# A change to a kernel

A Trainium2 kernel in Tile. Each change is traced through the code before it is run; then its result is given, and at the end why.

## The inputs

From the reference program:

~~~python
D_MODEL = 1024
BATCH = 1
SEQ = 512
DEPTH = 2
GRID_W = 64
CTX_LEN = 256
HEAD_DIM = 64
D_MIX = D_MODEL
RWKV_WIDTH = D_MIX // 4
RWKV_HEADS = RWKV_WIDTH // HEAD_DIM
RWKV_LORA_W = 64
RWKV_LORA_A = 64
RWKV_LORA_G = 128
RWKV_IN = 3 * RWKV_WIDTH + RWKV_LORA_W + RWKV_LORA_A + RWKV_LORA_G
RWKV_SPLITS = (RWKV_WIDTH, 2 * RWKV_WIDTH, 3 * RWKV_WIDTH, 3 * RWKV_WIDTH + RWKV_LORA_W, 3 * RWKV_WIDTH + RWKV_LORA_W + RWKV_LORA_A)
CONV_W = 3
GN_EPS = 64e-5
S5_WIDTH = D_MIX // 4
S5_CH = 16
S5_GROUPS = S5_WIDTH // S5_CH
S5_STATE = 64
ATT_WIDTH = D_MIX - RWKV_WIDTH - S5_WIDTH
ATT_HEADS = ATT_WIDTH // HEAD_DIM
ATT_KV_HEADS = 2
ATT_GQ = ATT_HEADS // ATT_KV_HEADS
WINDOW = 128
ATT_BLOCK = 128
ROPE_BASE = 10000.0
IN_SPLITS = (RWKV_IN, RWKV_IN + S5_WIDTH, RWKV_IN + S5_WIDTH + ATT_WIDTH, RWKV_IN + S5_WIDTH + ATT_WIDTH + ATT_KV_HEADS * HEAD_DIM)
D_IN = IN_SPLITS[-1] + ATT_KV_HEADS * HEAD_DIM
N_GROUPS = 4
EXPERTS_PER_GROUP = 8
TOP_K_EXPERT = 2
N_MOD = 6
~~~

The reference program's inputs, by name, type and shape:

~~~text
x: float32 [1, 512, 1024]
c: float32 [1, 1024]
ctx: float32 [1, 256, 1024]
c_ctx: float32 [1024]
w_mod: float32 [2, 1024, 6144]
b_mod: float32 [2, 6144]
w_in: float32 [2, 1024, 2048]
rwkv_conv: float32 [2, 3, 1024]
rwkv_w0: float32 [2, 2, 256]
rwkv_w2: float32 [2, 2, 64, 256]
rwkv_a0: float32 [2, 2, 256]
rwkv_a2: float32 [2, 2, 64, 256]
rwkv_g2: float32 [2, 128, 256]
rwkv_k_k: float32 [2, 256]
rwkv_k_a: float32 [2, 256]
rwkv_r_k: float32 [2, 4, 64]
rwkv_gn_w: float32 [2, 256]
rwkv_gn_b: float32 [2, 256]
s5_lam_re: float32 [2, 2, 16, 64]
s5_lam_im: float32 [2, 2, 16, 64]
s5_log_dt: float32 [2, 2, 16]
s5_b_re: float32 [2, 16, 64, 16]
s5_b_im: float32 [2, 16, 64, 16]
s5_c_re: float32 [2, 16, 16, 64]
s5_c_im: float32 [2, 16, 16, 64]
s5_d: float32 [2, 256]
s5_glu_w: float32 [2, 256, 256]
s5_glu_b: float32 [2, 256]
attn_sink: float32 [2, 8]
w_out: float32 [2, 1024, 1024]
ln1_g: float32 [2, 1024]
ln1_b: float32 [2, 1024]
ln2_g: float32 [2, 1024]
ln2_b: float32 [2, 1024]
router_group_w: float32 [2, 1024, 4]
router_group_b: float32 [2, 4]
router_expert_w: float32 [2, 1024, 32]
router_expert_b: float32 [2, 32]
expert_w_gate: float32 [2, 32, 1024, 512]
expert_w_up: float32 [2, 32, 1024, 512]
expert_w_down: float32 [2, 32, 512, 1024]
~~~

## The kernel

This version passes the check below. Parts that the changes do not touch are left out, as marked.

~~~python
import itertools
import math
from contextlib import ExitStack
import numpy as np
import concourse.bass as bass
import concourse.tile as tile
from concourse import mybir
from concourse.masks import make_identity
F32 = mybir.dt.float32
BF = mybir.dt.bfloat16
I32 = mybir.dt.int32
F32R = mybir.dt.float32r
AF = mybir.ActivationFunctionType
ALU = mybir.AluOpType
AX = mybir.AxisListType
PSUM = bass.MemoryType.PSUM
ET = mybir.EngineType
D = 1024
CT, LT = 256, 512
T = CT + LT
# ... lines 21 to 36 left out
    def bank(self):
        return self.ps.tile([128, 512], F32, name='b_' + self.stream[0], tag='b_' + self.stream[0], bufs=self.stream[1])
# ... lines 39 to 64 left out
def mod_c(k):
# ... lines 66 to 77 left out
    nc.vector.tensor_reduce(k.sel, pm.rearrange("p g s -> p s g"), axis=AX.X, op=ALU.add)
    k.cols = []
    for l in range(2):
        bc = k.cp.tile([128, 16], F32, name='bmc%d' % l)
        nc.scalar.dma_start(bc, k.a['b_mod'][l, 0:2048].rearrange("(j p) -> p j", p=128))
        k.cols.append((k.cp.tile([128, 2, 8, 2], F32, name='cols%d' % l), bc))
def mod_unit(k, l, mp, c0, n, bufs=2):
# ... lines 85 to 97 left out
    nc.scalar.copy(r, p)
# ... lines 99 to 112 left out
def x_turn(k, xr, i, x):
    for h in range(2):
# ... lines 115 to 117 left out
        (k.nc.vector.tensor_copy if h else k.nc.scalar.copy)(xr[:, 4 * h:4 * h + 4, 128 * i:128 * i + 128], p.rearrange("p (k t) -> p k t", k=4))
def x_split(k, l, xT, xr, kk):
    nc = k.nc
    cols = k.cols[l][0]
    for q, c in ((1, slice(0, CT)), (0, slice(CT, T))):
        if kk % 4 == 3:
            nc.vector.tensor_scalar(xr[:, kk, c], xr[:, kk, c], cols[:, 1, kk, q:q + 1], cols[:, 0, kk, q:q + 1], op0=ALU.mult, op1=ALU.add)
        else:
            nc.scalar.activation(xr[:, kk, c], xr[:, kk, c], AF.Identity, bias=cols[:, 0, kk, q:q + 1], scale=cols[:, 1, kk, q:q + 1])
    (nc.scalar.copy if kk % 4 == 3 else nc.vector.tensor_copy)(xT[0][:, kk], xr[:, kk])
    (nc.gpsimd if kk % 2 else nc.vector).tensor_tensor(xT[1][:, kk], xr[:, kk], xT[0][:, kk].bitcast(F32), op=ALU.subtract)
def ln_rows(k, l):
    gb = k.cp.tile([128, 2, 8], F32, name='lnc')
    for j, n in enumerate(('ln2_g', 'ln2_b')):
# ... lines 132 to 134 left out
    V = k.nc.vector
# ... lines 136 to 142 left out
def x_tile(k, l, P, xT, i, x, cols):
    nc = k.nc
    q = 1 if i < 2 else 0
    c = slice(128 * i, 128 * i + 128)
# ... lines 147 to 149 left out
    def rest():
        ts = [P.tile([128, 4, 128], F32, name='xm', bufs=2) for _ in ps]
        for kk in range(8):
# ... lines 153 to 155 left out
            else:
                nc.scalar.activation(t, p, AF.Identity, bias=cols[:, 0, kk, q:q + 1], scale=cols[:, 1, kk, q:q + 1])
        for h, t in enumerate(ts):
            g = slice(4 * h, 4 * h + 4)
            nc.scalar.copy(xT[0][:, g, c], t)
            nc.gpsimd.tensor_tensor(xT[1][:, g, c], t, xT[0][:, g, c].bitcast(F32), op=ALU.subtract)
    return rest
def win(k, l, pp, at, load=False):
    nc = k.nc
    if (l, at) not in k.win:
# ... lines 166 to 169 left out
    if len(w) == 1 and not load:
        r = w[0]
        w[:] = [pp.tile([128, 8, 256], F32R, name='win%d' % q, bufs=2) for q in range(2)]
        nc.scalar.copy(w[0], r)
        (nc.gpsimd if at in (1, 3) else nc.vector).tensor_tensor(w[1], r, w[0].bitcast(F32), op=ALU.subtract)
    return w
def proj(k, l, pp, xT, sink, tiles, segs=SEGS):
    nc = k.nc
    skip = () if l == 0 else (0, 1, 7, 10, 11, 12, 13)
    for m in tiles:
        wt = win(k, l, pp, m // 2)
        j = m % 2
        for c0, n in segs:
# ... lines 183 to 185 left out
            for kk in range(8):
                for q, (u, v) in enumerate(((0, 0), (0, 1), (1, 0))):
# ... lines 188 to 191 left out
def rwkv_consts(k):
    nc, c = k.nc, k.cp
    k.cum, k.msk = [], []
    for d in range(2):
# ... lines 196 to 200 left out
        k.cum.append(m)
        s = c.tile([128, 2, 64], F32, name='msk%d' % d)
        st = ALU.is_gt if d == 0 else ALU.is_lt
        for h in range(2):
            r = slice(64 * h, 64 * h + 64)
            nc.vector.tensor_scalar(s[r, 0, :], k.jp[r, r], 0.0, None, op0=st)
            nc.vector.tensor_scalar(s[r, 1, :], k.jp[r, r], 0.0, None, op0=op)
        k.msk.append(s)
# ... lines 209 to 216 left out
def rwkv_weights(k, l, rp, fp):
    nc, a = k.nc, k.a
    wa = fp.tile([128, 2, 2, 256], F32, name='wa2')
    for j, n in enumerate(('w2', 'a2')):
        r, z = slice(64 * j, 64 * j + 64), slice(64 - 64 * j, 128 - 64 * j)
# ... lines 222 to 240 left out
def conv_sink(k, P, cv, cvd, m, c0, p, n):
    nc = k.nc
    o = P.tile([128, 512], F32, name='cvs', bufs=2)
    nc.scalar.activation(o[:, :n], p[:, :n], AF.Copy, scale=cv[:, m, 1:2])
# ... lines 245 to 250 left out
def rwkv(k, l, st, cvd, Y, ys, streams, fill):
    nc, tc = k.nc, k.tc
    emit_ctx = l == 0
    P = k.pool('rwA', st)
    sS, sF = ExitStack(), ExitStack()
    Q = k.pool('rwS', sS, side='right')
    Fp = k.pool('rwF', sF)
    Rp = None
    pb, wa, g2 = rwkv_weights(k, l, P, Fp)
    V, G, A = nc.vector, nc.gpsimd, nc.scalar
    rec = k.dram('rec%d' % l, [12, 2, 128, 1024])
    sca = k.dram('sca%d' % l, [12, 8, 128, 64])
    atd = k.dram('atd%d' % l, [12, 128, 2, 256])
    def sigmoid(t):
        A.activation(t, t, AF.Tanh, scale=0.5)
        V.tensor_scalar(t, t, 0.5, 0.5, op0=ALU.mult, op1=ALU.add)
    GM, VT, GL = {}, {}, {}
    SB = 3
    FS, GS = streams
    bon, Ytm = {}, {}
    inv_o = k.dram('inv_out', [96, 64, 64])
    inv_t = k.dram('inv_t', [96, 32, 32])
    batches = (((0, 1, 2), (1, 0, 5)), ((3, 4, 5), (4, 3, 2)))
# ... lines 274 to 284 stand in the diff
        Cv = Fp.tile([128, 8, 128], F32, name='cvt', bufs=3)
        m0, m1 = (0, 8) if out else (2, 7)
        k.load = nc.sync.dma_start(Cv[:, m0:m1, :], cvd[i, :, m0:m1, :])
        A.activation(Cv[0:64, 6, :], Cv[0:64, 6, :], AF.Tanh)
        if out:
            GL[i] = P.tile([128, 128], F32, name='gl%d' % i)
            A.activation(GL[i], Cv[:, 7, :], AF.Tanh, scale=0.5)
            V.tensor_scalar(GL[i], GL[i], 0.5, 0.5, op0=ALU.mult, op1=ALU.add)
        p = k.bank()
        nc.tensor.matmul(p, Cv[:, 6, :], wa[:, 0].rearrange("r d n -> r (d n)"), start=True, stop=True)
        sg = Fp.tile([128, 512], F32, name='sg', bufs=2)
        V.tensor_tensor(sg, p, pb['w0'], op=ALU.add)
        sigmoid(sg)
        p = k.bank()
        nc.tensor.matmul(p, Cv[:, 6, :], wa[:, 1].rearrange("r d n -> r (d n)"), start=True, stop=True)
        av = Fp.tile([128, 2, 256], F32, name='av', bufs=3)
        V.tensor_tensor(av.rearrange("p d n -> p (d n)"), p, pb['a0'], op=ALU.add)
        sigmoid(av)
        rk = Fp.tile([128, 512], F32, name='rk', bufs=2)
        p = k.bank()
        for m in range(m0, 4):
            tr(k, p[:, m * 128:m * 128 + 128], Cv[:, m, :])
        o = slice(128 * m0, 512)
        A.copy(rk[:, o], p[:, o])
# ... lines 309 to 313 left out
        A.copy(VT[i], p[:, 0:256])
        kk = Fp.tile([128, 256], F32, name='kk', bufs=2)
        sq = Fp.tile([128, 256], F32, name='sq', bufs=1)
        G.tensor_tensor(kk, kt, pb['k_k'], op=ALU.mult)
        G.tensor_tensor(sq, kk, kk, op=ALU.mult)
        ss = Fp.tile([128, 4], F32, name='ss', bufs=2)
        V.tensor_reduce(ss, sq.rearrange("p (h n) -> p h n", h=4), axis=AX.X, op=ALU.add)
# ... lines 321 to 332 left out
        A.activation(gc, pg[:, 0:8], AF.Exp)
# ... lines 334 to 336 left out
        kd = Fp.tile([128, 2, 256], F32, name='kd', bufs=3)
# ... lines 338 to 340 left out
        at = Fp.tile([128, 2, 256], F32, name='e1', bufs=3)
        e2 = Fp.tile([128, 2, 256], F32, name='e2')
        V.scalar_tensor_tensor(at, sg.rearrange("p (d n) -> p d n", d=2), EM05, cm, op0=ALU.mult, op1=ALU.add)
        A.activation(at, at, AF.Exp)
        A.activation(e2, cm, AF.Exp, scale=-1.0)
        rh = None
        if out:
            rh = Fp.tile([128, 2, 256], F32, name='e3', bufs=3)
            A.activation(rh, cm, AF.Exp)
        V.tensor_tensor(at, at, kk[:, None, :].to_broadcast([128, 2, 256]), op=ALU.mult)
        if out:
            ks = Fp.tile([128, 256], F32, name='ks', tag='sq', bufs=1)
# ... lines 353 to 356 left out
            V.tensor_reduce(bon[i], ks.rearrange("p (h n) -> p h n", h=4), axis=AX.X, op=ALU.add)
            V.tensor_tensor(rh, rh, r[:, None, :].to_broadcast([128, 2, 256]), op=ALU.mult)
        kh, bt = kd, av
        V.tensor_tensor(kh, kd, e2, op=ALU.mult)
        G.tensor_tensor(bt, av, e2, op=ALU.mult)
# ... lines 362 to 366 left out
            nc.sync.dma_start(atd[z, :, 0], at[:, d, :])
        F[i] = at, rh, bt, kh
    def back(i):
        out = emit_ctx or i >= 2
        k.stream = GS
        at, rh, bt, kh = F.pop(i)
        n = 2 if out else 1
        j = len(done) % 2
        done.append(i)
        vv = vz[j]
        nc.scalar.dma_start(vv[0:64], rec[slot[i, 0], :, 0:64, 256:512].rearrange("c t x -> t c x"))
        for d in range(2):
            z = slot[i, d]
            ar = Fp.tile([128, 2, 2, 2, 64], F32, name='ar', bufs=2)
            p = k.bank()
            for s, src in ((0, at), (1, rh))[0:n]:
                for q in range(2):
                    tr(k, p[:, 256 * s + q * 128:256 * s + q * 128 + 128], src[:, d, q * 128:q * 128 + 128])
                A.copy(ar[:, s].rearrange("p c q t -> p q c t"), p[:, 256 * s:256 * s + 256].rearrange("p (q c t) -> p q c t", q=2, c=2))
            if out:
                nc.scalar.dma_start(rec[z, :, :, 640:768].rearrange("c p x -> p c x"), ar[:, 1].rearrange("p c q t -> p c (q t)"))
            bk = bz[(2 * j + d) % 2]
            p = k.bank()
# ... lines 390 to 409 stand in the diff
            p = k.bank()
            for h in range(4):
                q, hp = divmod(h, 2)
                for cp in range(2):
                    nc.tensor.matmul(p[64 * cp:64 * cp + 64, 64 * h:64 * h + 64], sc[:, 0, cp, hp, q, :], vv[:, cp, 64 * h:64 * h + 64], start=True, stop=True)
            r1 = Fp.tile([128, 256], F32, name='r1', bufs=2)
            A.copy(r1, p[:, 0:256])
            nc.scalar.dma_start(atd[z, :, 1], r1)
    def dblk(ap, s0, q):
        return bass.AP(tensor=ap.tensor, offset=ap.offset + s0 * 4096 + 2080 * q, ap=[[4096, 24], [64, 32], [1, 32]])
    def inverse(b):
        R = 4
        Bm = Q.tile([112, 32, 32], F32, name='Bm')
        tm = Q.tile([112, 32, 32], F32, name='itm')
        Xl = Q.tile([112, R, 32], F32, name='Xl')
        Xh = Q.tile([112, 32 - R, 32], F32, name='Xh')
        tl = Q.tile([112, R, 32], F32, name='tl')
        G.memset(Bm, 0.0)
        V.memset(tm, 0.0)
        s0 = b * 48
        for q in range(2):
            for d, t, o in ((0, Bm, 24 * q), (1, tm, 64 + 24 * q)):
                src = bass.AP(tensor=sca.tensor, offset=sca.offset + (6 * b + 3 * d) * 65536 + (64 + 32 * q) * 64 + 32 * q,
# ... lines 433 to 448 left out
        for q in range(2):
            f, v = slice(24 * q, 24 * q + 24), slice(64 + 24 * q, 88 + 24 * q)
# ... lines 451 to 456 left out
    def solve(i, d):
# ... lines 458 to 463 left out
        at = Q.tile([128, 2, 256], F32, name='atl', bufs=SB)
        nc.scalar.dma_start(at, atd[z])
        x = Q.tile([128, 4, 64], F32, name='x', bufs=SB)
        for cp in range(2):
# ... lines 468 to 472 left out
        for cp in range(2):
# ... lines 474 to 477 left out
            A.copy(w[v:v + 32], p[v:v + 32, 0:128].rearrange("p (h t) -> p h t", h=4))
        p = k.bank()
        for cp in range(2):
# ... lines 481 to 485 left out
        own = [slice(0, 64), slice(64, 128)]
# ... lines 487 to 489 left out
        for cp in range(2):
            p = k.bank()
            for hq, h in heads:
                hp, q = divmod(hq, 2)
                nc.tensor.matmul(p[64 * hp:64 * hp + 64, 64 * q:64 * q + 64], at[own[cp], 0, 64 * h:64 * h + 64], x[own[cp], hq, :], start=True, stop=True)
            for hq, h in heads:
                nc.tensor.matmul(p[64:128, 256 + 64 * h:320 + 64 * h], x[own[cp], hq, :], at[own[cp], 1, 64 * h:64 * h + 64], start=True, stop=True)
            A.activation(xa[:, cp], p[:, 0:128], AF.Copy, scale=-1.0)
# ... lines 498 to 501 left out
    S = [None, None]
    seen = set()
    def step(n, d):
        c = chain[d][n]
        i, cp = divmod(c, 2)
        lo = slice(64, 128)
        emit = emit_ctx or i >= 2
        S0 = S[d]
        R = Rp.tile([128, 1024], F32, name='rec%d' % d, bufs=3)
# ... lines 511 to 521 left out
        if n < 11:
            k.stream = (FS, GS)[d]
            p3 = k.bank()
            for h in (0, 2, 1, 3) if d else (1, 3, 0, 2):
                q, hp = divmod(h, 2)
                nc.tensor.matmul(p3[64 * hp:64 * hp + 64, 64 * q:64 * q + 64], kb[:, 64 * h:64 * h + 64], vu[:, 64 * h:64 * h + 64],
# ... lines 528 to 531 left out
            pv = p3[:, 0:128].rearrange("p (q v) -> p q v", q=2)
            if n:
                V.tensor_tensor(t, pv, S0[1], op=ALU.add)
            else:
                V.tensor_copy(t, pv)
# ... lines 537 to 544 left out
        if emit:
            late.append((n, d, i, cp, R, S0))
    late = []
    def output(n, d, i, cp, R, S0):
        own = slice(64 * cp, 64 * cp + 64)
        vu, rf = R[:, 256:512], R[:, 640:768]
        sc = R[:, 768:1024].rearrange("p (h t) -> p h t", h=4)
        k.stream = (FS, GS)[d]
        p4 = k.bank()
        if n:
            for q in range(2):
                nc.tensor.matmul(p4[own, 128 * q:128 * q + 128], rf[:, 64 * q:64 * q + 64], S0[0][:, q].rearrange("p h v -> p (h v)"),
                                 start=q == 0, stop=False, skip_group_check=True)
        for h in range(4):
            q, hp = divmod(h, 2)
            nc.tensor.matmul(p4[own, 64 * h:64 * h + 64], sc[:, 2 * hp + q, :], vu[:, 64 * h:64 * h + 64],
                             start=not n and h == 0, stop=True, skip_group_check=True)
# ... lines 562 to 564 left out
        if (i, cp) in seen:
            V.tensor_tensor(y[own], p4[own, 0:256], y[own], op=ALU.add)
        else:
            A.copy(y[own], p4[own, 0:256])
            seen.add((i, cp))
    def finish(tiles):
# ... lines 571 to 575 left out
        for j, i in enumerate(tiles):
            y = Ytm[i]
            V.tensor_reduce(mv[:, j], h4(y), axis=AX.X, op=ALU.add)
            V.tensor_scalar(mv[:, j], mv[:, j], 1.0 / 64, None, op0=ALU.mult)
            V.tensor_tensor(h4(y), h4(y), mv[:, j, :, None].to_broadcast([128, 4, 64]), op=ALU.subtract)
            s2 = Rp.tile([128, 256], F32, name='sq', bufs=1)
            G.tensor_tensor(s2, y, y, op=ALU.mult)
            V.tensor_reduce(vv[:, j], h4(s2), axis=AX.X, op=ALU.add)
# ... lines 584 to 586 left out
        for j, i in enumerate(tiles):
# ... lines 588 to 591 left out
            s2 = Rp.tile([128, 256], F32, name='sq', bufs=1)
            V.tensor_tensor(h4(s2), h4(VT[i]), bon[i][:, :, None].to_broadcast([128, 4, 64]), op=ALU.mult)
            G.tensor_tensor(y, y, s2, op=ALU.add)
# ... lines 595 to 601 left out
            A.copy(ys[i], p[:, 0:256].rearrange("p (m t) -> p m t", m=2))
    groups = {3: (0, 1), 9: (3, 4), 11: (2, 5)}
    def outputs(n):
        while late:
# ... lines 606 to 608 left out
    def steps(ns):
        for n in ns:
# ... lines 611 to 613 left out
            while live:
# ... lines 615 to 624 left out
    for j, i in enumerate(ahead):
# ... lines 626 to 656 left out
def rope_tables():
# ... lines 658 to 660 left out
    ang = np.concatenate([(pos // 64).astype(f)[:, None] * inv, (pos % 64).astype(f)[:, None] * inv], axis=1)
    c, s = np.cos(ang).T, np.sin(ang).T
    return np.stack([np.concatenate([c, c, c, c]), np.concatenate([-s, s, -s, s])]).astype(f)
def attn_consts(k):
# ... lines 665 to 668 left out
    for n, op in (('bl', ALU.is_lt), ('br', ALU.is_gt)):
        m = c.tile([128, 128], BF, name=n)
        nc.vector.tensor_scalar(m, k.jp, 0.0, -1e30, op0=op, op1=ALU.mult)
        k.band.append(m)
def attention(k, l, P, qd, kvd, yd, done):
    nc = k.nc
    V, A, G = nc.vector, nc.scalar, nc.gpsimd
    emit_ctx = l == 0
    sink = P.tile([128, 8], F32, name='sink')
    nc.sync.dma_start(sink, row(k.a['attn_sink'][l]).to_broadcast([128, 8]))
    vt = P.tile([128, 6, 128], F32, name='vta')
    for q in range(0, 6, 3):
        vT = P.tile([128, 384], F32, name='vT', tag='qr', bufs=1)
        nc.sync.dma_start(vT, kvd[:, 1, 128 * q:128 * q + 384])
        p = k.bank()
        for j in range(3):
            tr(k, p[:, 128 * j:128 * j + 128], vT[:, j * 128:j * 128 + 128])
        A.copy(vt[:, q:q + 3, :], p[:, 0:384].rearrange("p (j t) -> p j t", j=3))
    def rope(xs, turned, i, n):
        rp = P.tile([128, 2, 128], F32, name='rope', bufs=1)
        nc.sync.dma_start(rp, k.a['rope'][:, :, 128 * i:128 * i + 128].rearrange("s p t -> p s t"))
        G.tensor_tensor(turned, turned, rp[:, 1:2, :].to_broadcast([128, n, 128]), op=ALU.mult)
# ... lines 691 to 701 stand in the diff
        for h in range(2):
# ... lines 703 to 709 stand in the diff
        if q >= 2:
            qr = P.tile([128, 4, 128], F32, name='qr', tag='qr', bufs=1)
            for h in range(2):
                for b in range(2):
                    r = 64 * h + 32 * b
                    nc.sync.dma_start(qr[r:r + 32], qd[q, 64 * h + 32 - 32 * b:64 * h + 64 - 32 * b])
            rope([(slice(0, 128), qb)], qr, q - 2, 4)
        return qb
    def scores(u):
        qb, keys, e, v = u['qb'], u['keys'], u['e'], u['v']
        nk = len(keys)
        w = min(128 * nk, 512)
# ... lines 722 to 737 stand in the diff
                    nc.tensor.matmul(aa[r][:, 128 * c:128 * c + 128], k.idb, k.band[m], start=False, stop=True, skip_group_check=True)
            V.tensor_reduce(mx[:, 0, r:r + 1], aa[r][:, 0:w], axis=AX.X, op=ALU.max)
        sm = P.tile([128, 4, 2], F32, name='sm', bufs=3)
        src = mx[:, 0]
        if b is not None:
            V.tensor_reduce(mx[:, 1], b[:, 0:256].rearrange("p (r t) -> p r t", r=2), axis=AX.X, op=ALU.max)
            V.tensor_tensor(mx[:, 0], mx[:, 0], mx[:, 1], op=ALU.max)
        sk = sink[:, 4 * v + 2 * e:4 * v + 2 * e + 2]
        V.scalar_tensor_tensor(sm[:, 0], src, 0.125, sk, op0=ALU.mult, op1=ALU.max)
        V.tensor_scalar(sm[:, 1], sm[:, 0], -1.0, None, op0=ALU.mult)
        G.tensor_tensor(sm[:, 3], sk, sm[:, 0], op=ALU.subtract)
        A.activation(sm[:, 3], sm[:, 3], AF.Exp)
        s2 = P.tile([128, 2, 2], F32, name='s2', bufs=3)
        pr = P.tile([128, 2, 640], F32, name='pr', bufs=2)
        for r in range(2):
            A.activation(pr[:, r, 0:w], aa[r][:, 0:w], AF.Exp, bias=sm[:, 1, r:r + 1], scale=0.125, accum_out=s2[:, 0, r:r + 1])
            if b is not None:
                A.activation(pr[:, r, 512:640], b[:, 128 * r:128 * r + 128], AF.Exp, bias=sm[:, 1, r:r + 1], scale=0.125, accum_out=s2[:, 1, r:r + 1])
        G.tensor_tensor(sm[:, 2], sm[:, 3], s2[:, 0], op=ALU.add)
        if b is not None:
            G.tensor_tensor(sm[:, 2], sm[:, 2], s2[:, 1], op=ALU.add)
        V.reciprocal(sm[:, 2], sm[:, 2])
        for r in range(2):
            V.tensor_scalar(pr[:, r, 0:128 * nk], pr[:, r, 0:128 * nk], sm[:, 2, r:r + 1], None, op0=ALU.mult)
        u['pr'] = pr
    PT = {}
    def turn(u):
        pr, nk = u['pr'], len(u['keys'])
        for c0 in range(0, nk, 2):
            p = k.bank()
            n = min(2, nk - c0)
            for c in range(n):
                for r in range(2):
                    tr(k, p[:, 256 * c + 128 * r:256 * c + 128 * r + 128], pr[:, r, 128 * (c0 + c):128 * (c0 + c) + 128])
            t = P.tile([128, 512], F32, name='pt', bufs=6)
            (A.copy if c0 % 4 else V.tensor_copy)(t[:, 0:256 * n], p[:, 0:256 * n])
            PT[u['v'], c0 // 2] = t
    def values(u):
        q, keys, e = u['q'], u['keys'], u['e']
        nk = len(keys)
        if e == 0:
            u['ob']['t'] = P.tile([128, 512], F32, name='ob', bufs=1)
        ob = u['ob']['t']
        o = k.bank()
        for c in range(nk):
            for v in range(2):
                nc.tensor.matmul(o[64 * v:64 * v + 64, 0:256], vt[:, keys[c][0], 64 * v:64 * v + 64],
                                 PT[v, c // 2][:, 256 * (c % 2):256 * (c % 2) + 256], start=c == 0, stop=c == nk - 1)
        A.copy(ob[:, 256 * e:256 * e + 256], o[:, 0:256])
# ... lines 787 to 789 left out
    tiles = [(q, [(0, None), (1, None)]) for q in range(2)] if emit_ctx else []
    for i in range(4):
        keys = [(0, None), (1, None)]
        if i > 0:
            keys.append((i + 1, 0))
        if i < 3:
            keys.append((i + 3, 1))
        keys.append((i + 2, None))
        tiles.append((2 + i, keys))
    prev = None
    for q, keys in tiles:
        qb, ob = query(q), {}
        for e in range(2):
            for v in range(2):
                u = dict(q=q, keys=keys, e=e, v=v, qb=qb, ob=ob)
# ... lines 805 to 815 left out
    V = k.nc.vector
# ... lines 817 to 820 left out
    V.tensor_scalar(t, r, 1.4426950408889634, MAGIC, op0=ALU.mult, op1=ALU.add)
# ... lines 822 to 824 left out
    V.tensor_scalar(t, t, 127.0, 8388608.0, op0=ALU.add, op1=ALU.mult)
# ... lines 826 to 828 left out
    V.tensor_scalar(p, r, cs[7], cs[6], op0=ALU.mult, op1=ALU.add)
    for j in range(5, -1, -1):
        V.tensor_tensor(p, p, r, op=ALU.mult)
        V.tensor_scalar(p, p, cs[j], None, op0=ALU.add)
    V.tensor_tensor(out, p, i.bitcast(F32), op=ALU.mult)
# ... lines 834 to 840 left out
def s5_params(k, P, Z):
    nc, a = k.nc, k.a
    V, A, G = nc.vector, nc.scalar, nc.gpsimd
    N = 64
    pk = Z.tile([128, 44, N], F32, name='s_pk')
    ar, ai, ais, rc, rs, m8, cr, cs = pk[:, 0:9], pk[:, 9:18], pk[:, 18:27], pk[:, 27:34], pk[:, 34:41], pk[:, 41], pk[:, 42], pk[:, 43]
# ... lines 847 to 850 left out
    for n in ('re', 'im'):
# ... lines 852 to 857 left out
        A.copy(z[n], p[:, 0:N])
    def new(n, w=N):
        return P.tile([128, w], F32, name=n)
    def mul(o, x, y):
        V.tensor_tensor(o, x, y, op=ALU.mult)
# ... lines 863 to 866 left out
    V.tensor_scalar(q, r, 0.15915494309189535, MAGIC, op0=ALU.mult, op1=ALU.add)
    V.tensor_scalar(q, q, -MAGIC, None, op0=ALU.add)
    for c in (-6.28125, -1.9340515136718750e-3, -1.2556659146741148e-6):
        V.scalar_tensor_tensor(r, q, c, r, op0=ALU.mult, op1=ALU.add)
# ... lines 871 to 873 left out
    A.activation(ph[:, 0], r, AF.Sin, scale=0.5)
    mul(ph[:, 0], ph[:, 0], ph[:, 0])
    V.tensor_scalar(ph[:, 0], ph[:, 0], -2.0, 1.0, op0=ALU.mult, op1=ALU.add)
    V.memset(ar[:, 0], 1.0)
    V.memset(ai[:, 0], 0.0)
    mul(ar[:, 1], mag, ph[:, 0])
# ... lines 880 to 883 left out
        V.tensor_tensor(o_r, o_r, t, op=ALU.subtract)
        mul(o_i, x_r, y_i)
        mul(t, x_i, y_r)
        V.tensor_tensor(o_i, o_i, t, op=ALU.add)
    t4 = P.tile([128, 4, N], F32, name='s_t4')
    for n in (1, 2, 4):
        b = [128, n, N]
        cmul(ar[:, n + 1:2 * n + 1], ai[:, n + 1:2 * n + 1], ar[:, 1:n + 1], ai[:, 1:n + 1],
             ar[:, n:n + 1].to_broadcast(b), ai[:, n:n + 1].to_broadcast(b), t4[:, 0:n])
# ... lines 893 to 907 left out
    V.tensor_tensor(den, den, t, op=ALU.add)
    V.reciprocal(den, den)
    nr = new('s_nr')
    V.tensor_scalar(nr, ar[:, 1], -1.0, None, op0=ALU.add)
    mul(cr, nr, z['re'])
    mul(t, ai[:, 1], z['im'])
    V.tensor_tensor(cr, cr, t, op=ALU.add)
# ... lines 915 to 917 left out
    V.tensor_tensor(ci, ci, t, op=ALU.subtract)
# ... lines 919 to 929 left out
def s5_bc(k, l, P):
    nc, a = k.nc, k.a
    V, A = nc.vector, nc.scalar
    B = []
    for n in range(2):
# ... lines 935 to 937 left out
        B.append(t)
    C = []
    for n in range(2):
# ... lines 941 to 947 left out
        A.copy(u.rearrange("p g c -> p (g c)"), p[:, 0:256])
        C.append(u)
# ... lines 950 to 952 left out
def s5_z(pk, B, C):
    return dict(ar=pk[:, 0:9], ai=pk[:, 9:18], ais=pk[:, 18:27], rc=pk[:, 27:34], rs=pk[:, 34:41], m8=pk[:, 41], cr=pk[:, 42], cs=pk[:, 43], B=B, C=C)
def s5_tables(k, l, d, qt, z, P, Kc):
    nc = k.nc
    V, A, G = nc.vector, nc.scalar, nc.gpsimd
    gd = slice(16 * d + 4 * qt, 16 * d + 4 * qt + 4)
    gh = slice(4 * qt, 4 * qt + 4)
# ... lines 960 to 966 left out
        V.tensor_tensor(bb[n], bb[n], t, op=ALU.add if n == 0 else ALU.subtract)
# ... lines 968 to 974 left out
    order = (lambda x: rev(pw(x, 0, 8))) if d == 0 else (lambda x: pw(x, 0, 8))
    V.tensor_tensor(ep, order(z['ar'])[:, :, :, None].to_broadcast(s4), bb[0][:, :, None, :].to_broadcast(s4), op=ALU.mult)
    V.tensor_tensor(tp, order(z['ais'])[:, :, :, None].to_broadcast(s4), bb[1][:, :, None, :].to_broadcast(s4), op=ALU.mult)
    G.tensor_tensor(ep, ep, tp, op=ALU.add)
# ... lines 979 to 982 left out
    A.copy(em[0], p.rearrange("p (g x) -> p g x", g=4))
    pv = p.rearrange("p (g h x) -> p g h x", g=4, h=2)
    for h in range(2):
        V.tensor_copy(em[1][:, :, 64 * h:64 * h + 64], pv[:, :, 1 - h, :])
# ... lines 987 to 992 left out
    V.tensor_tensor(l1, pw(z['ar'], 0, 9)[:, :, :, None].to_broadcast(s9), c1[:, :, None, :].to_broadcast(s9), op=ALU.mult)
    V.tensor_tensor(t9, pw(z['ai'], 0, 9)[:, :, :, None].to_broadcast(s9), c2[:, :, None, :].to_broadcast(s9), op=ALU.mult)
    G.tensor_tensor(l1, l1, t9, op=ALU.add)
# ... lines 996 to 1002 left out
    pv = p[0:16].rearrange("p (g x) -> p g x", g=4)
    mid, far = (pv[:, :, 0:16], pv[:, :, 16:128]) if d == 0 else (pv[:, :, 112:128], pv[:, :, 0:112])
    V.tensor_tensor(Kc[:, :, 112:128], Kc[:, :, 112:128], mid, op=ALU.add)
    A.copy(Kc[:, :, 128:240] if d == 0 else Kc[:, :, 0:112], far)
    return w
def s5_turns(k, qt, z, P):
    V, G = k.nc.vector, k.nc.gpsimd
    C = P.tile([128, 2, 4, 96], F32, name='s_C', bufs=1)
    S = P.tile([128, 2, 4, 96], F32, name='s_S', bufs=1)
# ... lines 1012 to 1015 left out
    while n < 96:
# ... lines 1017 to 1024 left out
        V.tensor_tensor(t1, t1, x, op=ALU.subtract)
        G.tensor_tensor(t2, S[:, :, :, 0:e], pc, op=ALU.mult)
        G.tensor_tensor(y, C[:, :, :, 0:e], pS, op=ALU.mult)
        G.tensor_tensor(t2, t2, y, op=ALU.add)
# ... lines 1029 to 1031 left out
def s5(k, l, P, pk, BC, uF, yd):
    nc, a = k.nc, k.a
    V, A, G = nc.vector, nc.scalar, nc.gpsimd
# ... lines 1035 to 1042 left out
    zT = P.tile([128, 2, T], F32, name='s_zT')
# ... lines 1044 to 1057 left out
    for n, (qt, d) in enumerate(turn):
# ... lines 1059 to 1073 left out
        for g in range(4):
            p = py[0:96, 128 * g:128 * g + 128]
            for q, (lhs, tab) in enumerate(zip(E, (w['l1'][:, g, 1:9, :], w['l2'][:, g]))):
                nc.tensor.matmul(p, lhs[:, g, :], tab if d == 0 else tab[:, ::-1, :], start=d == 0 and q == 0 and g == 0, stop=False, skip_group_check=True)
        if d == 1:
            for g in range(4):
                nc.tensor.matmul(py[0:96, 128 * g:128 * g + 128], u[:, g, :], M[:, g, :], start=False, stop=True, skip_group_check=True)
            A.activation(zt[:, :, 4 * (qt % 2):4 * (qt % 2) + 4, :], py[0:96, :].rearrange("p (g t c) -> p t g c", g=4, t=8), AF.Gelu_apprx_tanh)
        yield 'r'
        if d == 1 and qt % 2:
            for t0 in (0, 4):
# ... lines 1085 to 1087 left out
                A.copy(zT[:, qt // 2, :].rearrange("p (j t) -> p t j", t=8)[:, t0:t0 + 4, :], p[:, 0:384].rearrange("p (t j) -> p t j", t=4))
            yield 'o'
    for m in range(2):
        for c0, n in SEGS[0 if emit_ctx else 1:]:
# ... lines 1092 to 1095 left out
            A.activation(sg[:, :n], p[:, :n], AF.Sigmoid, bias=gb[:, m:m + 1])
# ... lines 1097 to 1099 left out
def s5_chunks(k, P, u):
    A = k.nc.scalar
    ut = P.tile([96, 8, 8, 16], F32, name='s_ut', bufs=1)
    for s0 in (0, 4):
# ... lines 1104 to 1106 left out
        A.copy(ut[:, :, s0:s0 + 4, :], p[0:96, :].rearrange("p (s g c) -> p g s c", s=4, g=8))
    uT = P.tile([128, 8, 96], F32, name='s_uT', bufs=2)
    for q in range(2):
# ... lines 1110 to 1112 left out
        A.copy(uT[:, 4 * q:4 * q + 4, :], p[:, 0:384].rearrange("p (g j) -> p g j", g=4))
    return uT
def s5_scan(k, d, qt, z, P, w, uT):
    nc = k.nc
    V, G = nc.vector, nc.gpsimd
    E = P.tile([128, 4, 96], F32, name='s_E', bufs=2)
    E2 = P.tile([128, 4, 96], F32, name='s_E2', bufs=2)
    segs = ((0, slice(0, 96)),) if d == 0 else ((0, slice(31, None, -1)), (32, slice(95, 31, -1)))
    for n, dst in ((0, E), (1, E2)):
# ... lines 1122 to 1124 left out
        pv = p[:, 0:384].rearrange("p (g j) -> p g j", g=4)
        tab = w['C'] if n == 0 else w['S']
        for m0, js in segs:
            src = pv[:, :, js]
            m = slice(m0, m0 + src.shape[2])
            V.tensor_tensor(dst[:, :, m], src, tab[:, :, m], op=ALU.mult)
    G.tensor_tensor(E, E, E2, op=ALU.add)
# ... lines 1132 to 1136 left out
    for dst, tab, eng in ((GC, w['C'], V), (GS, w['S'], G)):
        if d == 0:
            V.memset(dst[:, :, 0], 0.0)
            eng.tensor_tensor(dst[:, :, 1:96], E2[:, :, 0:95], tab[:, :, 0:95], op=ALU.mult)
        else:
            V.memset(dst[:, :, 31], 0.0)
            eng.tensor_tensor(dst[:, :, 30::-1], E2[:, :, 0:31], tab[:, :, 0:31], op=ALU.mult)
            eng.tensor_tensor(dst[:, :, 95:31:-1], E2[:, :, 31:95], tab[:, :, 31:95], op=ALU.mult)
    return GC, GS
def brow(k, P, name, src, n=D, bufs=1):
# ... lines 1147 to 1149 left out
class Route:
    def __init__(self, k, l, P, NT):
        nc, a, self.k, self.l, self.P, self.W = k.nc, k.a, k, l, P, k.cp
# ... lines 1153 to 1164 left out
    def new(self, n, s, dt=F32, bufs=2):
        return self.P.tile(s, dt, name='r_' + n, bufs=bufs)
    def logits(self, j, hT):
# ... lines 1168 to 1173 left out
        nc.scalar.copy(lt, p[:, 0:128])
# ... lines 1175 to 1178 left out
    def choose(self, ts):
        k, nc, new, L = self.k, self.k.nc, self.new, self.L
        V = nc.vector
        def along(x, sh):
            return x[:, :, None].to_broadcast(sh)
        def first(out, val, n, rev):
# ... lines 1185 to 1187 left out
            V.tensor_reduce(m, t, axis=AX.X, op=ALU.max)
# ... lines 1189 to 1192 left out
        V.tensor_reduce(gm, g, axis=AX.X, op=ALU.max)
        V.tensor_tensor(gd, g, along(gm, s4), op=ALU.subtract)
        nc.scalar.activation(ge, gd, AF.Exp)
# ... lines 1196 to 1199 left out
        V.tensor_reduce(e8, sel.rearrange("p t g j -> p t j g"), axis=AX.X, op=ALU.add)
        V.tensor_reduce(m1, e8, axis=AX.X, op=ALU.max)
        V.tensor_tensor(e8, e8, along(m1, s8), op=ALU.subtract)
# ... lines 1203 to 1205 left out
        V.tensor_reduce(d, e8b, axis=AX.X, op=ALU.max)
        V.tensor_tensor(e8b, e8b, along(d, s8), op=ALU.subtract)
# ... lines 1208 to 1212 left out
        A = new('A', [128, 2, 32], BF)
        V.tensor_tensor(A, Ef[:, 0], Ef[:, 1], op=ALU.add)
        V.tensor_reduce(gs, ge, axis=AX.X, op=ALU.add)
        nc.scalar.activation(d, d, AF.Exp)
        V.scalar_tensor_tensor(den, d, 1.0, gs, op0=ALU.add, op1=ALU.mult)
# ... lines 1218 to 1220 left out
        def rank():
# ... lines 1222 to 1230 left out
            V.tensor_reduce(pf, tm, axis=AX.X, op=ALU.add)
# ... lines 1232 to 1235 left out
            for j, t in enumerate(ts):
                for i in range(2):
                    s = nc.gpsimd.indirect_dma_start(out=self.tab, out_offset=bass.IndirectOffsetOnAxis(ap=pos[:, i, j:j + 1], axis=0),
# ... lines 1239 to 1241 left out
                    self.scat.append(s)
        return rank
    def finish(self):
        k, nc, W = self.k, self.k.nc, self.W
        V = nc.vector
# ... lines 1247 to 1251 left out
        V.tensor_tensor(cnt, self.base, k.eb, op=ALU.subtract)
        V.tensor_tensor(tv, cnt[:, :, None].to_broadcast([128, 32, 11]), k.thr[:, None, :].to_broadcast([128, 32, 11]), op=ALU.is_gt)
        V.tensor_reduce(nf, tv, axis=AX.X, op=ALU.add)
# ... lines 1255 to 1258 left out
        V.tensor_reduce(np2, nf.rearrange("p (j h) -> p j h", h=2), axis=AX.X, op=ALU.max)
# ... lines 1260 to 1270 left out
        pi, pv = p[:, 0:16 * NB].rearrange("p (b j) -> p b j", j=16), p[:, 16 * NB:48 * NB].rearrange("p (b e) -> p b e", e=32)
# ... lines 1272 to 1275 left out
        for o in range(NB):
            tr(k, pv[:, o, :], tf[:, o].rearrange("e h s -> e (h s)"))
        dx = W.tile([128, NB, 32], I32, name='dx')
        V.tensor_copy(dx, pv)
# ... lines 1280 to 1282 left out
        while s < 32:
# ... lines 1284 to 1288 left out
        G = nc.gpsimd
        V.tensor_tensor(lv, ce[:, None, :].to_broadcast([128, 24, 32]), k.cnt[:, :, None].to_broadcast([128, 24, 32]), op=ALU.is_le)
        V.tensor_reduce(li[:, 0], lv, axis=AX.X, op=ALU.add)
        V.tensor_tensor(lv, lv, ce[:, None, :].to_broadcast([128, 24, 32]), op=ALU.mult)
        V.tensor_reduce(li[:, 1], lv, axis=AX.X, op=ALU.max)
# ... lines 1294 to 1302 left out
def mixing(k, l, sO, sR, before, yd, ys, x_src, x1, hd, NTOK):
    nc, a = k.nc, k.a
    V, G, A = nc.vector, nc.gpsimd, nc.scalar
# ... lines 1306 to 1321 left out
    def part(i):
# ... lines 1323 to 1335 left out
        for h in range(2):
            c = slice(512 * h, 512 * h + 512)
# ... lines 1338 to 1343 left out
    for _ in range(2):
        ready.append(parts.pop(0))
# ... lines 1346 to 1348 left out
    P = k.pool('mix', sR, side='right')
    R = k.pool('route', sR, side='right')
# ... lines 1351 to 1365 left out
    def norm(i):
# ... lines 1367 to 1382 left out
        for h in range(2):
            c = slice(512 * h, 512 * h + 512)
# ... lines 1385 to 1391 left out
        r = slice(128 * (i - t0), 128 * (i - t0) + 128)
# ... lines 1393 to 1395 left out
        for q in range(2):
# ... lines 1397 to 1399 left out
            (A.copy if q else V.tensor_copy)(hT[:, 4 * q:4 * q + 4, :], p.rearrange("p (k t) -> p k t", k=4))
        def affine():
            V.tensor_scalar(sb[:, 1:2], mv[:, 0:1], sb[:, 0:1], -1.0, op0=ALU.mult, op1=ALU.mult)
            A.activation(t, t, AF.Identity, bias=sb[:, 1:2], scale=sb[:, 0:1])
# ... lines 1404 to 1409 left out
    while groups:
        g = groups[0]
        if all(i in ys and i in ready for i in g):
            groups.pop(0)
            for j, i in enumerate(g):
                hT, late = norm(i)
                while pend:
                    pend.pop(0)()
                rt.logits(j, hT)
                (pend if groups else rt.late).append(late)
# ... lines 1420 to 1424 left out
        else:
            if parts:
                ready.append(parts.pop(0))
                part(ready[-1])
            while pend:
# ... lines 1430 to 1432 left out
    while pend:
# ... lines 1434 to 1436 left out
NB = 3
# ... lines 1438 to 1462 left out
def tokens_T(k, M, xg):
# ... lines 1464 to 1467 left out
    for q in range(2):
        p = k.bank()
        pv = p.rearrange("p (k t) -> p k t", k=4)
        for kk in range(4):
            tr(k, pv[:, kk, 0:n], xv[:, 4 * q + kk, :])
        (nc.scalar.copy if q else nc.vector.tensor_copy)(xT[:, 4 * q:4 * q + 4, :], pv[:, :, 0:n])
    return xT
def ffn_up(k, M, xT, wg, wu, more=''):
# ... lines 1476 to 1485 left out
def ffn_down(k, M, a, wd, dst, yb, gate, more=''):
# ... lines 1487 to 1491 left out
    cp = nc.vector.tensor_copy(aT, pa[:, 0:256].rearrange("p (j x) -> p j x", j=2))
    py = k.bank()
# ... lines 1494 to 1498 left out
    ev = nc.scalar.copy(y, py) if gate is None else nc.vector.tensor_tensor(y, py, gate, op=ALU.mult)
    sc = nc.gpsimd.indirect_dma_start(out=yb, out_offset=bass.IndirectOffsetOnAxis(ap=dst, axis=0), in_=y, in_offset=None,
                                      bounds_check=3071, oob_is_err=False)
    k.tc.declare_no_dep(sc.ins, group=yb.tensor.name, reason="rows of another choice")
    k.tc.add_to_no_dep_group(yb.tensor.name, sc.ins)
    return mm, cp, ev, sc
class Weights:
    def __init__(self, k, l, *pools):
        a = k.a
        self.k, self.tiles, self.n, self.ws, self.after = k, [], 0, {}, None
        for P in pools:
            self.add(P, (0, 1, 2))
        self.src = [(a['expert_w_gate'][l], {'k': 8}, FE), (a['expert_w_up'][l], {'k': 8}, FE), (a['expert_w_down'][l], {'p': 128}, D)]
    def add(self, P, order):
        for j in range(3):
            P.tile([128, 4096], F32, name='w%d' % j)
        self.tiles += [(P, j) for j in order]
    def tile(self):
        P, j = self.tiles[self.n % len(self.tiles)]
        self.n += 1
        return P.tile([128, 4096], F32, name='w%d' % j)
# ... lines 1520 to 1529 left out
    def get(self, e):
        w = self.ws.setdefault(e, [])
        while len(w) < 3:
            w.append(self.fetch(e, len(w)))
        return w
AHEAD = 3
def token_rows(k, M):
    xg = [M.tile([128, D], F32, name='xg%d' % q) for q in range(AHEAD)]
    xo = [M.tile([128, D], F32, name='xo%d' % q) for q in range(3)]
    for j, x in enumerate(xg + xo):
        (k.nc.gpsimd if j % 2 else k.nc.vector).memset(x, 0.0)
    return xg, xo
def gathers(k, rt, wts, hd, NTOK, xg, xo):
    nc, tc = k.nc, k.tc
    def gather(out, idx):
        return nc.gpsimd.indirect_dma_start(out=out, out_offset=None, in_=hd, in_offset=bass.IndirectOffsetOnAxis(ap=idx, axis=0),
# ... lines 1546 to 1560 left out
    wts.after = gs[0]
# ... lines 1562 to 1610 left out
def combine(k, l, P, w, yb, x1, put):
    nc, a = k.nc, k.a
    V, G, A = nc.vector, nc.gpsimd, nc.scalar
# ... lines 1614 to 1625 left out
    for i in range(t0, 6):
        t = i - t0
        uvx[i] = [P.tile([128, D], F32, name='c' + n, bufs=6) for n in 'uvx']
        for y, r in zip(uvx[i], (yf[t * 128:t * 128 + 128, :], yf[768 + t * 128:768 + t * 128 + 128, :], x1[t * 128:t * 128 + 128])):
            nc.sync.dma_start(y, r)
        if t == 1 and l == 0:
            gts.append(rows(mr[0, 3]))
        elif t == 1:
            gb = rows(a['ln2_g'][l]), rows(a['ln2_b'][l])
    def scale(i):
        A.activation(uvx[i][0], uvx[i][0], AF.Copy, scale=w[:, 0, i - t0:i - t0 + 1])
# ... lines 1637 to 1642 left out
    def moments(i):
# ... lines 1644 to 1647 left out
        V.scalar_tensor_tensor(u, x, ALPHA, u, op0=ALU.mult, op1=ALU.add)
# ... lines 1649 to 1653 left out
        uvx[i].append(sb)
    rest = {}
    def norm(i):
        u, v, x, sb = uvx[i]
        A.activation(u, u, AF.Identity, bias=sb[:, 1:2], scale=sb[:, 0:1])
# ... lines 1659 to 1662 left out
    for i in range(t0, 11):
        for j, f in ((1, outputs), (4, follow), (2, moments), (3, norm), (0, scale)):
# ... lines 1665 to 1671 left out
def s5_sink(k, uF):
    def sink(m, c0, p, n):
        k.nc.scalar.copy(uF[:, m - 8, c0:c0 + n], p[:, :n])
    return sink
def input_side(k, l, W, pk, BC, xT, uF):
    nc = k.nc
    dr = {n: k.dram(n + str(l), s) for n, s in (('cvd', [6, 128, 8, 128]), ('qd', [6, 128, 4, 128]), ('kvd', [128, 2, T]), ('yd', [6, 128, 8, 128]))}
    with ExitStack() as st:
        S = k.pool('s5', st)
        cv = conv_weights(k, l, S)
        def sink(m, c0, p, n):
# ... lines 1683 to 1686 left out
            nc.scalar.copy(o[:, :n], p[:, :n])
            if m < 14:
                to_tiles(k, dr['qd'], m - 10, c0, n, o, nc.scalar)
            else:
                nc.gpsimd.dma_start(dr['kvd'][:, m - 14, c0:c0 + n], o[:, :n])
        with k.tc.manual_schedule(engines={ET.PE}):
            if uF is None:
                uF = S.tile([128, 2, T], F32, name='uF')
# ... lines 1695 to 1699 left out
            for n, step in enumerate(s5(k, l, S, pk, BC, uF, dr['yd'])):
# ... lines 1701 to 1708 left out
                for _ in itertools.islice(tiles, u[j % len(u)]):
# ... lines 1710 to 1714 left out
def trunk(tc, a, out):
    k = K(tc, a)
    nc = k.nc
    with ExitStack() as st:
        k.cp = k.pool('c', st)
# ... lines 1720 to 1728 left out
        x2 = k.dram('x2', [T, D])
        gb = ln_rows(k, 0)
        sX, sZ = ExitStack(), ExitStack()
        X = k.pool('xt', sX, side='right')
        xT = [X.tile([128, 8, T], F32R, name='xT%d' % q) for q in range(2)]
# ... lines 1734 to 1736 left out
        with ExitStack() as s1:
# ... lines 1738 to 1741 left out
            xr = z.tile([128, 8, T], F32, name='xr')
            with ExitStack() as s2:
                mp = k.pool('mod', s2)
                k.stream = ('x', 3)
                pk = s5_params(k, k.pool('s5t', s2), Z)
# ... lines 1747 to 1764 left out
        for l in range(2):
            NTOK = T if l == 0 else LT
# ... lines 1767 to 1777 left out
            with ExitStack() as s1:
# ... lines 1779 to 1781 left out
                att = attention(k, l, k.pool('att', sA, side='right'), dr['qd'], dr['kvd'], dr['yd'], done)
                def before(i=None):
                    for _ in iter(lambda: i in done or next(att, True), True):
# ... lines 1785 to 1789 left out
                def fill(at):
# ... lines 1791 to 1794 left out
                    with tc.issue_after(k.load.ins):
                        for _ in itertools.islice(att, n):
# ... lines 1797 to 1799 left out
                    for _ in itertools.islice(mixes, x):
# ... lines 1801 to 1804 left out
                while not k.rest:
                    next(mixes)
            with ExitStack() as s1:
# ... lines 1808 to 1812 left out
                while not k.normed:
# ... lines 1814 to 1816 left out
                *_, rt = mixes
# ... lines 1818 to 1822 left out
                with ExitStack() as s2:
                    psum(s2)
                    k.stream = ('m', 8)
                    wts.add(k.pool('wc', s2, side='right'), (1, 2, 0))
                    experts(k, l, k.pool('moe', s2), wts, rt, yb, *rows, *gs)
            if l == 0:
                sX = ExitStack()
                X = k.pool('xt', sX, side='right')
                xT = [X.tile([128, 8, T], F32R, name='xT%d' % q) for q in range(2)]
                W = k.pool('win', sX, side='right')
                uF = W.tile([128, 2, T], F32, name='uF')
            with ExitStack() as s1:
# ... lines 1835 to 1837 left out
                def put(i, n, g, b):
# ... lines 1839 to 1843 left out
                    if l == 0:
# ... lines 1845 to 1847 left out
                        def more():
                            rest()
                            if i % 2:
                                for m in (8, 9):
                                    todo[m % 2 if i < 5 else 0].append(lambda m=m: list(proj(k, 1, W, xT, lambda *x: todo[1].append(lambda: s5_sink(k, uF)(*x)), (m,), ((128 * i - 128, 256),))))
# ... lines 1853 to 1865 left out
def kernel(**inputs):
# ... lines 1867 to 1870 left out
    for name in _INS + ['rope']:
        a = rope_tables() if name == 'rope' else np.ascontiguousarray(inputs[name])
# ... lines 1873 to 1879 left out
~~~

## The check

Each version is built for the chip and then run in the instruction-level simulator with its race detector on. The run must end, and the outputs must be finite and agree with the reference within bounds. A version can fail by a data race, a semaphore race, a deadlock, NaN or inf, wrong values, a read of memory that it has not written, or a refusal by the build. The simulator fills memory that was never written with NaN and refuses most reads of bytes that still belong to an earlier tile. Tile gives a tile its slot at its first write; tiles of one tag take their slots in the order in which the code first writes them, while other ready work may be reordered; a deadlock over slots is found when the kernel is built.

## Change 1, to the kernel above

~~~diff
--- before.py
+++ after.py
@@ -274,11 +274,9 @@
     slot = {(i, d): 6 * b + 3 * d + j for b in range(2) for d in range(2) for j, i in enumerate(batches[b][d])}
     F, done = {}, []
     vz = [Fp.tile([128, 2, 256], F32, name='vz%d' % j) for j in range(2)]
-    bz = [Fp.tile([128, 2, 2, 2, 2, 64], F32, name='bz%d' % j) for j in range(2)]
+    bz = [Fp.tile([128, 2, 2, 2, 64], F32, name='bz%d' % j) for j in range(2)]
     for j in range(2):
         G.memset(vz[j][64:128], 0.0)
-        for hp in range(2):
-            G.memset(bz[j][64 - 64 * hp:128 - 64 * hp, hp], 0.0)
     def front(i):
         out = emit_ctx or i >= 2
         k.stream = FS
@@ -390,20 +388,18 @@
             for s, src in ((0, bt), (1, kh)):
                 for q in range(2):
                     tr(k, p[:, 256 * s + q * 128:256 * s + q * 128 + 128], src[:, d, q * 128:q * 128 + 128])
-                pv = p[:, 256 * s:256 * s + 256].rearrange("p (q c t) -> p q c t", q=2, c=2)
-                for hp in range(2):
-                    r_ = slice(64 * hp, 64 * hp + 64)
-                    A.copy(bk[r_, hp, :, :, 1 - s, :], pv[r_])
+                A.copy(bk[:, :, :, 1 - s, :], p[:, 256 * s:256 * s + 256].rearrange("p (q c t) -> p q c t", q=2, c=2))
             sc = Fp.tile([128, 2, 2, 2, 2, 64], F32, name='sc', bufs=2)
+            pvs = [k.bank().rearrange("p (c q s t) -> p c q s t", c=2, q=2, s=2) for _ in range(2)]
+            for q in range(2):
+                for cp in range(2):
+                    for hp in range(2):
+                        r_ = slice(64 * hp, 64 * hp + 64)
+                        nc.tensor.matmul(pvs[hp][:, cp, q, 0:n, :], bk[r_, q, cp].rearrange("p s t -> p (s t)"),
+                                         ar[r_, 0:n, cp, q, :], start=True, stop=True)
             for hp in range(2):
-                p = k.bank()
-                pv = p.rearrange("p (c q s t) -> p c q s t", c=2, q=2, s=2)
-                for q in range(2):
-                    for cp in range(2):
-                        nc.tensor.matmul(pv[:, cp, q, 0:n, :], bk[:, hp, q, cp].rearrange("p s t -> p (s t)"),
-                                         ar[:, 0:n, cp, q, :], start=True, stop=True)
                 for s in range(n):
-                    V.tensor_tensor(sc[:, s, :, hp], pv[:, :, :, s, :], k.msk[d][:, None, s:s + 1, :].to_broadcast([128, 2, 2, 64]), op=ALU.mult)
+                    V.tensor_tensor(sc[:, s, :, hp], pvs[hp][:, :, :, s, :], k.msk[d][:, None, s:s + 1, :].to_broadcast([128, 2, 2, 64]), op=ALU.mult)
             nc.sync.dma_start(sca[z].rearrange("a p t -> p a t"), sc[:, 0].rearrange("p c h q t -> p (c h q) t"))
             if out:
                 nc.sync.dma_start(rec[z, :, :, 768:1024].rearrange("c p x -> p c x"), sc[:, 1].rearrange("p c h q t -> p c (h q t)"))
@@ -691,11 +687,9 @@
         for r, x in xs:
             V.tensor_tensor(x, x, rp[r, 0:1, :].to_broadcast([r.stop - r.start, n, 128]), op=ALU.mult)
             V.tensor_tensor(x, x, turned[r], op=ALU.add)
-    kz = P.tile([128, 2, 2, T], F32, name='kz')
+    kz = P.tile([128, 2, T], F32, name='kz')
     for h in range(2):
-        r = slice(64 * h, 64 * h + 64)
-        (G if h else V).memset(kz[r, :, 1 - h, :], 0.0)
-        nc.sync.dma_start(kz[r, :, h, :], kvd[:, 0, :].rearrange("(v p) t -> p v t", p=64))
+        nc.sync.dma_start(kz[64 * h:64 * h + 64], kvd[:, 0, :].rearrange("(v p) t -> p v t", p=64))
     for i in range(4):
         t = P.tile([128, 2, 128], F32, name='kr', tag='qr', bufs=1)
         c = slice(CT + 128 * i, CT + 128 * i + 128)
@@ -703,7 +697,7 @@
             for b in range(2):
                 nc.sync.dma_start(t[64 * h + 32 * b:64 * h + 32 * b + 32],
                             kvd[:, 0, c].rearrange("(v b p) t -> b p v t", p=32, b=2)[1 - b])
-        rope([(slice(64 * h, 64 * h + 64), kz[64 * h:64 * h + 64, :, h, c]) for h in range(2)], t, i, 2)
+        rope([(slice(0, 128), kz[:, :, c])], t, i, 2)
     def query(q):
         qb = P.tile([128, 4, 128], F32, name='qb', bufs=2)
         nc.sync.dma_start(qb, qd[q])
@@ -722,16 +716,20 @@
         mx = P.tile([128, 2, 2], F32, name='mx', bufs=3)
         aa = [k.bank(), k.bank()]
         b = k.bank() if nk > 4 else None
-        for r in range(2):
-            c = 0
-            while c < nk:
-                f = c + 1
-                while f < nk and f != 4 and keys[f][0] == keys[f - 1][0] + 1:
-                    f += 1
+        runs, c = [], 0
+        while c < nk:
+            f = c + 1
+            while f < nk and f != 4 and keys[f][0] == keys[f - 1][0] + 1:
+                f += 1
+            runs.append((c, f))
+            c = f
+        order = [[x for x in runs if x[0] >= 4] + [x for x in runs if x[0] < 4], runs]
+        for x in zip(*order):
+            for r, (c, f) in enumerate(x):
+                q = slice(64 * r, 64 * r + 64)
                 dst = aa[r][:, 128 * c:128 * f] if c < 4 else b[:, 128 * r:128 * r + 128]
-                nc.tensor.matmul(dst, qb[:, 2 * v + e, :], kz[:, v, r, 128 * keys[c][0]:128 * keys[f - 1][0] + 128],
+                nc.tensor.matmul(dst, qb[q, 2 * v + e, :], kz[q, v, 128 * keys[c][0]:128 * keys[f - 1][0] + 128],
                                  start=c == 0 or (c == 4 and r == 0), stop=True, skip_group_check=True)
-                c = f
         for r in range(2):
             for c, (t, m) in enumerate(keys):
                 if m is not None:
~~~

### Trace

1. The hunks in order.
- Hunk 1: `bz` drops its `hp` axis, [128,2,2,2,2,64] to [128,2,2,2,64]. The GpSimd memsets of the zero half go.
- Hunk 2: `bk` is filled by one `A.copy` per `s` over 128 partitions. The score matmuls become K=64 on rows `r_`, alternating `hp` between two PSUM tiles `pvs[0]` and `pvs[1]`, both created before the loop.
- Hunk 3: `kz` drops its `h` axis, to [128,2,768]. Its memsets go, and one DMA fills each partition half.
- Hunk 4: `rope` is called once, on all 128 partitions of `kz[:, :, c]`.
- Hunk 5: the attention score matmuls become K=64 on rows `64*r`. They are issued in pairs from two orders of `runs`, into `aa[0]`, `aa[1]` and `b`.

2. `bk` writes and reads. The copy goes to `bk[:, :, :, 1 - s, :]`, shape [128,2,2,64] (q, c, t), from the view `p q c t` of the same shape. s=0 fills slot 1 and s=1 fills slot 0, so all 512 elements per partition are written before the matmuls. The operand `bk[r_, q, cp]` is [64,2,64], flattened to 128 columns. Does any read need the removed zeros? The old matmul summed 128 rows, of which the 64 outside `r_` met zeros. The new one sums only `r_`, and `ar[r_, 0:n, cp, q, :]` starts at the same partition, 0 or 64. The sum is the same. The removed memsets carried only the wait of the first matmuls on GpSimd, and the copy now supplies every byte read.

3. Banks in `back`. `pvs[0]` receives only rows 0:64 and `pvs[1]` only rows 64:128, so each row tile has a PSUM tile of its own. All eight matmuls have `start=True, stop=True` into disjoint columns. The Trainium skill, "PSUM — Partial Sum Buffer", states that such a start clears bits, not data, so earlier blocks survive. With n=1 only slot s=0 is written, and `for s in range(n)` reads only that slot.

4. Slots in `back`. Two tiles of tag `b_` + GS are now live at once: `pvs[0]` stays at least until its last matmul, which in the order written follows the first write of `pvs[1]`. The transpose bank `p` is released once the two copies into `bk` finish, before the matmuls need it. Two slots suffice. The `bufs` of GS is set in lines left out, so this stays open.

5. `kz`. Each DMA writes `kz[64h:64h+64]`, [64,2,768], from `(v p) t -> p v t` with p=64, also [64,2,768]. Both halves are fully written, the two copies identical. In `rope`, `rp[r, 0:1, :]` with r=0:128 broadcasts to [128,2,128], which matches `kz[:, :, c]`, and `turned[r]` is the whole tile `t`, written by four 32-partition DMAs. Per partition the arithmetic equals the two old half calls. Both SBUF inputs start at partition 0. The old operand `kz[:, v, r]` was non-zero only on rows 64r:64r+64, which are exactly the rows of `kz[q, v]` and `qb[q, 2v+e]`.

6. Runs by hand.
- Context tiles: keys 0,1 give runs [(0,2)].
- i=0: keys 0,1,3,2 give (0,2),(2,3),(3,4).
- i=1: keys 0,1,2,4,3 give (0,3),(3,4),(4,5).
- i=2: keys 0,1,3,5,4 give (0,2),(2,3),(3,4),(4,5).
- i=3: keys 0,1,4,5 give (0,2),(2,4).

For nk ≤ 4 both orders equal `runs`, `b` is None, and each row tile writes only its own `aa[r]`. Both lists always have the same length, so `zip` drops nothing.

7. Issue order for i=1:
- m1: r0 (4,5) to `b[:, 0:128]`, start.
- m2: r1 (0,3) to `aa[1][:, 0:384]`, start.
- m3: r0 (0,3) to `aa[0][:, 0:384]`, start.
- m4: r1 (3,4) to `aa[1][:, 384:512]`.
- m5: r0 (3,4) to `aa[0][:, 384:512]`.
- m6: r1 (4,5) to `b[:, 128:256]`, no start.

For i=2 there are eight matmuls, again with r0's write of `b` first and r1's last.

8. Written-bits. In each `aa[r]` the run with c=0 still comes first and carries the start. Later runs find their bits clear and overwrite, and the mask matmuls with `start=False` then add onto set bits. In `b`, m1 clears the whole bank on all four quadrants. m6 finds columns 128:256 clear and overwrites them. No other start touches `b` in between, so the values hold.

9. Slots in attention. The first write now goes to `b`, then `aa[1]`, then `aa[0]`. Three tiles of one tag were already needed together when `b` is used, since the `Exp` reads of `aa[0]`, `aa[1]` and `b` wait for the maxima taken from all three. The changed order needs no further slot.

10. Does bank `b` take writes from two row tiles with nothing ordering them? m1 uses rows 0:64 and m6 uses rows 64:128. Both write all 128 partitions of one bank. Before the change both were full 128-row matmuls, so queue order was enough. The Trainium skill, "PSUM — Partial Sum Buffer", states that different row tiles must not access one bank at the same time, that software has to synchronise them, and that disjoint columns do not help. Tile gives two TensorE instructions queue order only, which does not cover the row-tile case. No semaphore lies between m1 and m6, and no full-row matmul either, since the mask matmuls come after m6.

11. Does the spacing close it? The Trainium skill, "TensorE: Matmul & The Clock Gate", states that matmuls start and end in program order and that those on different row groups run concurrently. m3 and m5 sit on m1's rows, and m2 and m4 sit on m6's rows. So four matmuls (six for i=2) separate the pair in time, and a real overlap on the chip is unlikely. That same text describes back-to-back matmuls as overlapping fill with drain, and it gives no rule that an intervening matmul is a completion signal for an earlier one. The separation is therefore distance, not an ordering. Whether the race detector counts an intervening matmul of the same rows as ordering is not stated; the Trainium skill does not say.

12. Weighing. Values, initialisation and operand start partitions hold in steps 2 to 8. The GS slot count is open but needs only two. The one rule broken by printed lines is the shared bank `b`, written by row tiles 0 and 64 without a wait, in every unit of query tiles i=1 and i=2. The intervening matmuls leave a real possibility that the detector accepts it. The forecast is a PSUM bank conflict between m1 and m6, reported as a data race, with a pass as the close second.

Verdict before the run: it fails with a data race (chance of passing: 42 in 100).

### Result

The version failed with a data race.

~~~text
PsumBankConflict: PSUM bank conflict (core 0): PE WRITE(b_a_5148) and the earlier PE WRITE(b_a_5148) both use PSUM bank 5, partitions 0-31, and nothing orders them: the earlier instruction is PE instruction #1919 and engine PE is only synchronized with PE instructions through #1914. PSUM collision: two Tensor Engine matmuls from different row tiles (stationary operands at SBUF partitions 0 and 64, tiling mode 64x128) write the same PSUM bank quadrant (partitions 0-127 and 0-127) without ordering. The PE array runs different row tiles of one tiling mode concurrently; on trn2 this is NRT error 1004 (PSUM_COLLISION) at 4 or more fp32 columns per matmul and silently wrong sums at 1-2 columns.
Prior Instruction I-5149 :  PE Matmult wait:S[DVE_49]>=857 out=[dt.float32@b_a_5148_set:[[512, 128], [1, 128]]] in=[dt.float32@kz_2812_set+384:[[1536, 64], [1, 128]], dt.float32@qb_5133_set:[[512, 64], [1, 128]]] start_tensor_calc=True stop_tensor_calc=True tile_size=(64, 128) tile_position=(0, 0) 
Current Instruction I-5154 :  PE Matmult out=[dt.float32@b_a_5148_set+128:[[512, 128], [1, 128]]] in=[dt.float32@kz_2812_set+98688:[[1536, 64], [1, 128]], dt.float32@qb_5133_set+32768:[[512, 64], [1, 128]]] start_tensor_calc=False stop_tensor_calc=True tile_size=(64, 128) tile_position=(64, 0)  update:S[PE_49]+=2
~~~

## Trying a fix

Step 10: I-5149 is m1, I-5154 is m6, in `b_a_5148`, bank 5; PE is synchronized only through #1914, before #1919. The repair orders m6 after m1's completion: a Vector read of m1's columns between them supplies that without a fourth `b_a` slot.

~~~diff
--- before.py
+++ after.py
@@ -731,4 +731,6 @@
                 nc.tensor.matmul(dst, qb[q, 2 * v + e, :], kz[q, v, 128 * keys[c][0]:128 * keys[f - 1][0] + 128],
                                  start=c == 0 or (c == 4 and r == 0), stop=True, skip_group_check=True)
+                if c >= 4 and r == 0:
+                    V.tensor_reduce(mx[:, 1, 0:1], dst, axis=AX.X, op=ALU.max)
         for r in range(2):
             for c, (t, m) in enumerate(keys):
@@ -739,5 +741,5 @@
         src = mx[:, 0]
         if b is not None:
-            V.tensor_reduce(mx[:, 1], b[:, 0:256].rearrange("p (r t) -> p r t", r=2), axis=AX.X, op=ALU.max)
+            V.tensor_reduce(mx[:, 1, 1:2], b[:, 128:256], axis=AX.X, op=ALU.max)
             V.tensor_tensor(mx[:, 0], mx[:, 0], mx[:, 1], op=ALU.max)
         sk = sink[:, 4 * v + 2 * e:4 * v + 2 * e + 2]
~~~

The early reduce waits for m1; m6 waits for the reduce, because Tile serialises two engines on one bank even at disjoint columns. Key block 4 carries no mask, so its maximum is final, and the two reduces fill both `mx[:, 1]` entries. No PSUM slot is added. The remaining risks are a scheduling cycle through the new PE wait on Vector, which seems unlikely since it points to earlier work, and a second fault hidden behind the first. Chance of passing: 87 in 100.

The patched version passed the check.

The run confirms that the Vector read between m1 and m6 orders them for the detector, and that the values stay within bounds; the patched version was not run on a chip. The patch cures the fault. It keeps the 64-row matmuls and the shared `b`, but m6 now waits for Vector's reduce of `b[:, 0:128]`. The two edits were tested only together.

## Why change 1 failed

The rule comes from the Trainium skill, "PSUM — Partial Sum Buffer", and the message agrees: different row tiles may not access one bank at once, and software must synchronise them. In the passing kernel the shared `b` was safe because both writes were full 128-row matmuls against the zero-padded `kz`, for which program order suffices.

An actual overlap would raise error 1004 on a chip. Whether four intervening matmuls prevent it was not run.

The trace in hindsight. Step 10 decided it, and it holds, as does step 7's issue order.

The result settles step 11's doubt about the detector: the four intervening matmuls, two on each row tile, did not count as ordering. Its "a real overlap on the chip is unlikely" was a guess and remains not run. Step 4 rested on the left-out `bufs` of GS; the kernel built, so the slots sufficed. Step 9's slot count still holds for the patched version, which adds no tile. The trace named no second fault, and the run of the patched version showed none.

To carry over. When full 128-row matmuls are cut into 64-row tiles, list every PSUM bank they write and check that none receives writes from both row tiles of one tiling mode in the same 32-partition quadrant unless a wait or an explicit drain orders them. Disjoint columns and spacing in the TensorE queue are not an ordering.
